# Expert-visit pipeline regrouped from single visits to pairs, across weight loads, tensor, scalar and vector engines

A Trainium2 kernel in raw Bass, reviewed for correctness before it was run.

## The reference

~~~python
import functools
import jax, jax.numpy as jnp
from jax import lax
import numpy as np
D_MODEL = 1024
BATCH = 1
SEQ = 512
DEPTH = 1
DEC_BATCH = 8
DEC_SEQ = 8
PAST_LEN = 4096
PAGE_SIZE = 128
CONV_CH = D_MODEL // 2
CONV_WIDTH = 31
N_HEADS = 8
HEAD_DIM = (D_MODEL // 2) // N_HEADS
ATT_W = N_HEADS * HEAD_DIM
N_IDX_HEADS = 8
IDX_DIM = 64
IDX_TOPK_MAX = 256
Q_BLOCK = 128
N_GROUPS = 4
EXPERTS_PER_GROUP = 8
N_EXPERTS = N_GROUPS * EXPERTS_PER_GROUP
TOP_K_IN_GROUP = 2
D_EXPERT = D_MODEL // 4
PLE_DIM = 256
LN_EPS = 1e-5
DEEPNORM_ALPHA = (2.0 * DEPTH) ** 0.25
DEEPNORM_BETA = (8.0 * DEPTH) ** -0.25
IDX_SCALE = (N_IDX_HEADS * IDX_DIM) ** -0.5
IN_SIZES = (CONV_CH, CONV_CH, ATT_W, ATT_W, ATT_W, N_IDX_HEADS * IDX_DIM, IDX_DIM, N_IDX_HEADS, D_MODEL, D_MODEL)
IN_COLS = sum(IN_SIZES)
IN_SPLITS = tuple(int(c) for c in np.cumsum(IN_SIZES)[:-1])
kernel_name = 'hybrid_conv_dsa_hmoe_deepnorm_step'
def layer_norm(x, g, b):
    xf = x.astype(jnp.float32)
    mu = jnp.mean(xf, axis=-1, keepdims=True)
    var = jnp.mean(jnp.square(xf - mu), axis=-1, keepdims=True)
    y = (xf - mu) * lax.rsqrt(var + LN_EPS) * g.astype(jnp.float32) + b.astype(jnp.float32)
    return y.astype(x.dtype)
def causal_depthwise_conv(buf, w, b):
    y = lax.conv_general_dilated(buf, w[:, None, :].astype(buf.dtype), window_strides=(1,), padding='VALID',
                                 dimension_numbers=('NWC', 'WIO', 'NWC'), feature_group_count=buf.shape[-1])
    return y + b
def indexer_scores(qi, wi, ki):
    s = jax.nn.relu(jnp.einsum('bqhd,bsd->bqhs', qi, ki).astype(jnp.float32))
    return jnp.einsum('bqhs,bqh->bqs', s, wi.astype(jnp.float32)) * IDX_SCALE
def select_keys(scores, q_pos, topk):
    key_pos = jnp.arange(scores.shape[-1])
    admissible = key_pos[None, None, :] <= q_pos[None, :, None]
    masked = jnp.where(admissible, scores, -jnp.inf)
    _, idx = lax.top_k(masked, topk)
    valid = idx <= q_pos[None, :, None]
    return idx, valid
def gather_rows(a, idx):
    return jax.vmap(lambda ab, ib: ab[ib])(a, idx)
def attend_selected(q, kg, vg, valid):
    logits = jnp.einsum('bqhd,bqkhd->bqhk', q, kg).astype(jnp.float32) * (HEAD_DIM ** -0.5)
    logits = jnp.where(valid[:, :, None, :], logits, -jnp.inf)
    p = jax.nn.softmax(logits, axis=-1).astype(vg.dtype)
    return jnp.einsum('bqhk,bqkhd->bqhd', p, vg)
def sparse_attention_prompt(q, k, v, qi, ki, wi):
    B, T = q.shape[0], q.shape[1]
    qblk = min(Q_BLOCK, T)
    nb = T // qblk
    topk = min(IDX_TOPK_MAX, T // 4)
    def blockify(a):
        return jnp.moveaxis(a.reshape((B, nb, qblk) + a.shape[2:]), 1, 0)
    def one_block(args):
        q_b, qi_b, wi_b, start = args
        q_pos = start + jnp.arange(qblk)
        idx, valid = select_keys(indexer_scores(qi_b, wi_b, ki), q_pos, topk)
        return attend_selected(q_b, gather_rows(k, idx), gather_rows(v, idx), valid)
    starts = jnp.arange(nb) * qblk
    out = lax.map(one_block, (blockify(q), blockify(qi), blockify(wi), starts))
    return jnp.moveaxis(out, 0, 1).reshape(q.shape)
def sparse_attention_sample(q, k_new, v_new, qi, ki_new, wi, cache_k, cache_v, cache_kidx, page_table, layer):
    B, T = q.shape[0], q.shape[1]
    page = cache_k.shape[2]
    past = page_table.shape[1] * page
    ki_past = cache_kidx[layer, page_table].reshape(B, past, IDX_DIM)
    ki_all = jnp.concatenate([ki_past, ki_new.astype(ki_past.dtype)], axis=1)
    q_pos = past + jnp.arange(T)
    topk = min(IDX_TOPK_MAX, (past + T) // 4)
    idx, valid = select_keys(indexer_scores(qi, wi, ki_all), q_pos, topk)
    is_past = idx < past
    pidx = jnp.minimum(idx, past - 1)
    phys = jnp.take_along_axis(page_table, (pidx // page).reshape(B, -1), axis=1).reshape(pidx.shape)
    off = pidx % page
    nidx = jnp.clip(idx - past, 0, T - 1)
    sel = is_past[..., None, None]
    kg = jnp.where(sel, cache_k[layer, phys, off], gather_rows(k_new, nidx))
    vg = jnp.where(sel, cache_v[layer, phys, off], gather_rows(v_new, nidx))
    return attend_selected(q, kg, vg, valid)
def token_mixing(h, conv_prefix, attend_fn, w_in, b_gate, conv_w, conv_b, lnc_g, lnc_b, w_conv_out, w_attn_out, w_o):
    B, T, _ = h.shape
    a_glu, b_glu, q, k, v, qi, ki, wi, g_c, g_a = jnp.split(h @ w_in, IN_SPLITS, axis=-1)
    glu = a_glu * jax.nn.sigmoid(b_glu)
    buf = jnp.concatenate([conv_prefix.astype(glu.dtype), glu], axis=1)
    c = jax.nn.silu(layer_norm(causal_depthwise_conv(buf, conv_w, conv_b), lnc_g, lnc_b))
    conv_branch = c @ w_conv_out
    q = q.reshape(B, T, N_HEADS, HEAD_DIM)
    k = k.reshape(B, T, N_HEADS, HEAD_DIM)
    v = v.reshape(B, T, N_HEADS, HEAD_DIM)
    qi = qi.reshape(B, T, N_IDX_HEADS, IDX_DIM)
    o = attend_fn(q, k, v, qi, ki, wi)
    attn_branch = o.reshape(B, T, ATT_W) @ w_attn_out
    gc = jax.nn.sigmoid(g_c + b_gate[:D_MODEL])
    ga = jax.nn.sigmoid(g_a + b_gate[D_MODEL:])
    mix = (gc * conv_branch + ga * attn_branch) @ w_o
    return mix, k, v, ki, buf[:, -(CONV_WIDTH - 1):]
def hier_moe(x, w_rg, b_rg, w_re, b_re, w_eg, w_eu, w_ed):
    N = x.shape[0]
    gl = (x @ w_rg).astype(jnp.float32) + b_rg.astype(jnp.float32)
    pg = jax.nn.softmax(gl, axis=-1)
    grp = jnp.argmax(gl, axis=-1)
    el = ((x @ w_re).astype(jnp.float32) + b_re.astype(jnp.float32)).reshape(N, N_GROUPS, EXPERTS_PER_GROUP)
    el_g = jnp.take_along_axis(el, grp[:, None, None], axis=1)[:, 0]
    top_p, top_i = lax.top_k(jax.nn.softmax(el_g, axis=-1), TOP_K_IN_GROUP)
    top_p = top_p / jnp.sum(top_p, axis=-1, keepdims=True)
    gate = jnp.take_along_axis(pg, grp[:, None], axis=1) * top_p
    eid = grp[:, None] * EXPERTS_PER_GROUP + top_i
    combine = jnp.sum(jax.nn.one_hot(eid, N_EXPERTS, dtype=jnp.float32) * gate[..., None], axis=1)
    hg = jnp.einsum('nd,edf->nef', x, w_eg)
    hu = jnp.einsum('nd,edf->nef', x, w_eu)
    hidden = jax.nn.silu(hg) * hu * combine[..., None].astype(x.dtype)
    return jnp.einsum('nef,efd->nd', hidden, w_ed)
def channel_stage(x1, p, w_rg, b_rg, w_re, b_re, w_eg, w_eu, w_ed, w_pg, w_pp, ln2_g, ln2_b):
    B, T, D = x1.shape
    ffn = hier_moe(x1.reshape(B * T, D), w_rg, b_rg, w_re, b_re, w_eg, w_eu, w_ed).reshape(B, T, D)
    ple = jax.nn.sigmoid(x1 @ w_pg) * (p @ w_pp)
    return layer_norm(DEEPNORM_ALPHA * x1 + ffn + ple, ln2_g, ln2_b)
def setup_inputs(seed: int = 0) -> dict:
    key = jax.random.key(seed)
    ks = jax.random.split(key, 40)
    f32 = jnp.float32
    def nrm(i, shape, scale):
        return jax.random.normal(ks[i], shape, f32) * scale
    n_pages = PAST_LEN // PAGE_SIZE
    n_used = DEC_BATCH * n_pages
    n_pool = n_used + max(1, n_used // 4)
    page_table = jax.random.permutation(ks[0], n_pool)[:n_used].reshape(DEC_BATCH, n_pages).astype(jnp.int32)
    L = DEPTH
    return {
        'x_prompt': nrm(1, (BATCH, SEQ, D_MODEL), 1.0),
        'x_sample': nrm(2, (DEC_BATCH, DEC_SEQ, D_MODEL), 1.0),
        'cache_k': nrm(3, (L, n_pool, PAGE_SIZE, N_HEADS, HEAD_DIM), 1.0),
        'cache_v': nrm(4, (L, n_pool, PAGE_SIZE, N_HEADS, HEAD_DIM), 1.0),
        'cache_kidx': nrm(5, (L, n_pool, PAGE_SIZE, IDX_DIM), 1.0),
        'state_conv': nrm(6, (L, DEC_BATCH, CONV_WIDTH - 1, CONV_CH), 0.5),
        'page_table': page_table,
        'p_prompt': nrm(7, (L, BATCH, SEQ, PLE_DIM), 1.0),
        'p_sample': nrm(8, (L, DEC_BATCH, DEC_SEQ, PLE_DIM), 1.0),
        'ln0_g': 1.0 + nrm(9, (D_MODEL,), 0.02),
        'ln0_b': nrm(10, (D_MODEL,), 0.02),
        'w_in': nrm(11, (L, D_MODEL, IN_COLS), D_MODEL ** -0.5),
        'b_gate': nrm(12, (L, 2 * D_MODEL), 0.1),
        'conv_w': nrm(13, (L, CONV_WIDTH, CONV_CH), CONV_WIDTH ** -0.5),
        'conv_b': nrm(14, (L, CONV_CH), 0.02),
        'lnc_g': 1.0 + nrm(15, (L, CONV_CH), 0.02),
        'lnc_b': nrm(16, (L, CONV_CH), 0.02),
        'w_conv_out': nrm(17, (L, CONV_CH, D_MODEL), CONV_CH ** -0.5),
        'w_attn_out': nrm(18, (L, ATT_W, D_MODEL), ATT_W ** -0.5),
        'w_o': nrm(19, (L, D_MODEL, D_MODEL), DEEPNORM_BETA * D_MODEL ** -0.5),
        'ln1_g': 1.0 + nrm(20, (L, D_MODEL), 0.02),
        'ln1_b': nrm(21, (L, D_MODEL), 0.02),
        'w_rg': nrm(22, (L, D_MODEL, N_GROUPS), D_MODEL ** -0.5),
        'b_rg': nrm(23, (L, N_GROUPS), 0.01),
        'w_re': nrm(24, (L, D_MODEL, N_EXPERTS), D_MODEL ** -0.5),
        'b_re': nrm(25, (L, N_EXPERTS), 0.01),
        'w_eg': nrm(26, (L, N_EXPERTS, D_MODEL, D_EXPERT), D_MODEL ** -0.5),
        'w_eu': nrm(27, (L, N_EXPERTS, D_MODEL, D_EXPERT), D_MODEL ** -0.5),
        'w_ed': nrm(28, (L, N_EXPERTS, D_EXPERT, D_MODEL), DEEPNORM_BETA * D_EXPERT ** -0.5),
        'w_pg': nrm(29, (L, D_MODEL, D_MODEL), D_MODEL ** -0.5),
        'w_pp': nrm(30, (L, PLE_DIM, D_MODEL), DEEPNORM_BETA * PLE_DIM ** -0.5),
        'ln2_g': 1.0 + nrm(31, (L, D_MODEL), 0.02),
        'ln2_b': nrm(32, (L, D_MODEL), 0.02),
    }
def reference(x_prompt, x_sample, cache_k, cache_v, cache_kidx, state_conv, page_table, p_prompt, p_sample,
              ln0_g, ln0_b, w_in, b_gate, conv_w, conv_b, lnc_g, lnc_b, w_conv_out, w_attn_out, w_o,
              ln1_g, ln1_b, w_rg, b_rg, w_re, b_re, w_eg, w_eu, w_ed, w_pg, w_pp, ln2_g, ln2_b):
    hp = layer_norm(x_prompt, ln0_g, ln0_b)
    hs = layer_norm(x_sample, ln0_g, ln0_b)
    kp_l, vp_l, kip_l, cp_l = [], [], [], []
    ks_l, vs_l, kis_l, cs_l = [], [], [], []
    for l in range(DEPTH):
        mix_w = (w_in[l], b_gate[l], conv_w[l], conv_b[l], lnc_g[l], lnc_b[l], w_conv_out[l], w_attn_out[l], w_o[l])
        ffn_w = (w_rg[l], b_rg[l], w_re[l], b_re[l], w_eg[l], w_eu[l], w_ed[l], w_pg[l], w_pp[l], ln2_g[l], ln2_b[l])
        zero_prefix = jnp.zeros((hp.shape[0], CONV_WIDTH - 1, CONV_CH), hp.dtype)
        mix_p, k_p, v_p, ki_p, c_p = token_mixing(hp, zero_prefix, sparse_attention_prompt, *mix_w)
        x1p = layer_norm(DEEPNORM_ALPHA * hp + mix_p, ln1_g[l], ln1_b[l])
        hp = channel_stage(x1p, p_prompt[l], *ffn_w)
        sample_attend = functools.partial(sparse_attention_sample, cache_k=cache_k, cache_v=cache_v,
                                          cache_kidx=cache_kidx, page_table=page_table, layer=l)
        mix_s, k_s, v_s, ki_s, c_s = token_mixing(hs, state_conv[l], sample_attend, *mix_w)
        x1s = layer_norm(DEEPNORM_ALPHA * hs + mix_s, ln1_g[l], ln1_b[l])
        hs = channel_stage(x1s, p_sample[l], *ffn_w)
        kp_l.append(k_p); vp_l.append(v_p); kip_l.append(ki_p); cp_l.append(c_p)
        ks_l.append(k_s); vs_l.append(v_s); kis_l.append(ki_s); cs_l.append(c_s)
    new_k_prompt = jnp.stack(kp_l)
    new_v_prompt = jnp.stack(vp_l)
    new_kidx_prompt = jnp.stack(kip_l)
    new_conv_prompt = jnp.stack(cp_l)
    new_k_sample = jnp.stack(ks_l)
    new_v_sample = jnp.stack(vs_l)
    new_kidx_sample = jnp.stack(kis_l)
    new_conv_sample = jnp.stack(cs_l)
    return (hp, hs, new_k_prompt, new_v_prompt, new_kidx_prompt, new_conv_prompt,
            new_k_sample, new_v_sample, new_kidx_sample, new_conv_sample)
_drawn_inputs = setup_inputs
def setup_inputs(seed=0):
    import zlib
    import numpy as np
    out = dict(_drawn_inputs(seed))
    spreads = {}
    factors = {'b_gate': 5.451,
     'conv_b': 4.188,
     'lnc_g': 7.607,
     'lnc_b': 8.0,
     'b_rg': 32.265,
     'b_re': 6.689,
     'ln2_g': 24.126,
     'ln2_b': 22.912,
     'cache_k': 3.455,
     'cache_kidx': 2.823}
    for name, (base, spread) in spreads.items():
        noise = np.random.default_rng([zlib.crc32(name.encode()), seed]).standard_normal(out[name].shape)
        drawn = base * np.exp(spread * noise) if base else spread * noise
        out[name] = __import__('jax').numpy.asarray(drawn.astype(out[name].dtype))
    for name, factor in factors.items():
        out[name] = (out[name] * factor).astype(out[name].dtype)
    return out
~~~

## The kernel before

This version passed the check below.

Parts that the change does not touch are left out, as marked.

~~~python
from contextlib import ExitStack
import numpy as np
import concourse.bass as bass
from concourse import mybir
F32 = mybir.dt.float32
I32 = mybir.dt.int32
U32 = mybir.dt.uint32
ALU = mybir.AluOpType
ACT = mybir.ActivationFunctionType
AX = mybir.AxisListType
P = 128
D = 1024
KC = D // P
NP = 512
NB, NQ = 8, 8
NS = NB * NQ
N = NP + NS
HN = N // 2
PT = NP // P
TILES = [(t * P, P) for t in range(PT)] + [(NP, NS)]
NT = len(TILES)
H, HD = 8, 64
CC = H * HD // P
CW = 31
PRE = CW - 1
PAGES, PG, NPOOL = 32, 128, 320
PAST = PAGES * PG
HALF = PAST // 2
WORK = HALF + NQ // 2
TOPS = 256
TOPP = 128
NG, EG, NE, F = 4, 8, 32, 256
FC = F // P
PLE = 256
EPS = 1e-5
GQ = 4
NGR = NS // GQ
KEYS = TOPS + NS
ALPHA = 2.0 ** 0.25
ISC = float((H * HD) ** -0.5)
ASC = float(HD ** -0.5)
NEG = -3.0e38
TAKEN = -3.3e38
CUT = -3.2e38
FAR = -1.0e30
C_A, C_B, C_Q, C_K, C_V, C_QI, C_KI, C_GC, C_GA = 0, 512, 1024, 1536, 2048, 2560, 3072, 3144, 4168
GW = 256
WSLOTS = 3
RING = 4
TR = 4
KXS = 6
KXP = 8
BLK = 32
NSLOT = 6
NVISIT = (2 * N + NE * (BLK - 1)) // BLK
NBLK = -(-NVISIT // 2)
NLIST = 2 * NBLK
XR = 5
XEARLY = 3
YR = 8
NOWHERE = 999
def visit_blocks():
    lengths = [len(range(j, NVISIT, NSLOT)) for j in range(NSLOT)]
    return [sum(lengths[:q % NSLOT]) + q // NSLOT for q in range(NVISIT)] + [NOWHERE] * (NLIST - NVISIT)
VISITS = visit_blocks()
assert sorted(VISITS)[:NVISIT] == list(range(NVISIT)) and NVISIT * BLK >= 2 * N + NE * (BLK - 1)
def constants():
    i = np.arange(P)
# ... lines 69 to 97 left out
CONST, CCOL = constants()
UNITS = PT * H
PCONV = 2
SHARED = 12
TAPS = [CW] * PCONV + [SHARED, 0]
ADDS = sum(n - 1 for n in TAPS if n)
GATES = [[("gcP", g, c), ("gcS", g, c)] for g in range(4) for c in range(2)]
BY_VECTOR = 8
MICRO = ("T", "KQ", "QK", "EX", "PT", "PV", "OS", "croot", "lroot")
# ... lines 107 to 144 left out
TENSOR = {"T": 1.2, "KQ": 0.0, "QK": 3.2, "EX": 0.0, "PT": 0.8, "PV": 3.1, "OS": 1.0}
SCALAR = {"ncS": 0.7, "ncP": 0.7, "gcP": 0.5, "gcS": 0.5, "gaP": 0.5, "gaS": 0.5, "cv": 0.7, "cn": 3.7, "pv": 0.3, "cbP": 0.5, "cbS": 0.5, "abP": 0.7, "oT": 0.4, "abS": 0.4, "abT": 0.4,
          "T": 1.15, "EX": 0.72, "PT": 0.5, "croot": 0.25}
VECTOR = {"cstat": 1.2, "cnorm": 0.8, "csilu": 0.8, "cbP": 0.45, "cbS": 0.45, "abP": 1.5, "abT": 0.9, "osum": 0.8, "max": 1.1, "sum": 0.2, "om": 0.8, "KQ": 2.3, "weigh": 0.5, "conv": 1.03, "bias": 0.4}
ENDING = [("abP", 0, 0), ("oT",), ("abP", 0, 1), ("abS", 0), ("abP", 1, 0), ("abT", 0), ("abP", 1, 1),
          ("abP", 2, 0), ("abS", 1), ("abP", 2, 1), ("abT", 1), ("abP", 3, 0), ("abP", 3, 1)]
def merged(picks):
# ... lines 152 to 164 left out
    def vector(job, ready):
        nonlocal dve
        while waiting and dve + vector_time(waiting[0]) <= ready + 0.4:
            aside()
        dve = max(dve, ready + HOP) + vector_time(job)
# ... lines 170 to 185 left out
    def released(job):
        kind, a = job[0], job[1:]
        t = pe
        if kind not in MICRO and len(ring) >= RING:
            t = max(t, act_end[ring[-RING]])
        if kind in ("T", "KQ"):
# ... lines 192 to 201 left out
        elif kind == "qk":
            wait = pending(lambda j: j[0] == "bias" and j[1] <= a[0] // H)
            t = max(t, dve + wait - 1.0) if wait else t
        elif kind == "pt":
            t = max(t, dve_end[("weigh", a[0])])
        elif kind == "pv":
            t = max(t, act_end[("pt", a[0] + 1)])
        elif kind == "cv" and a[0] == 0:
            t = max(t, dve + pending(lambda j: j[0] == "conv"))
        elif kind == "cn":
# ... lines 212 to 225 left out
    def blocked(job):
        if job[0] in ("T", "KQ") and job[1]:
            return ("QK", job[1] - 1) not in pe_end
        if job[0] == "QK":
# ... lines 230 to 232 left out
        old, following = slots[-TR], slots[1 - TR]
        if job[0] in ("cbP", "cbS", "abP") and following[0] == "qk" and ("weigh", following[1]) not in dve_end:
            return True
        return old[0] == "qk" and ("pt", old[1]) not in pe_end
    def scalar(ready, took, needs=None):
        nonlocal act, table
        if needs and needs != table:
            table = needs
            took += TABLE
        act = max(act, ready + HOP) + took
        return act
    def put(job):
# ... lines 245 to 252 left out
        begin = start(job)
        took = 1.6 if kind == "QK" and a[0] >= BY_VECTOR else TENSOR[kind] if kind in TENSOR else cost(job)
        if begin - pe > 1.2:
            slow = begin + 3.0
        pe = pe_end[job] = begin + took + (min(took, (slow - begin) / 2) if begin < slow else 0.0)
        if kind not in MICRO:
            ring.append(job)
        ready = pe
        if kind in ("pi", "qk", "cbP", "cbS", "abP", "abT"):
            if len(slots) >= 4:
                old = slots[-4]
                ready = max(ready, pe_end[("pt", old[1])] if old[0] == "qk" and ("pt", old[1]) in pe_end else dve_end.get(old, 0.0))
            slots.append(job)
        if kind in ("pi", "qk", "pt"):
# ... lines 267 to 278 left out
        elif kind == "qk":
            u = a[0]
            settle(lambda j: j[0] == "bias" and j[1] <= u // H)
            vector(("unit", u), done)
            for v in [u - 1] * (u > 0) + [u] * (u == UNITS - 1):
# ... lines 284 to 289 left out
        elif kind in ("QK", "PT", "PV"):
            ready = {"QK": pe, "PT": act_end.get(("EX", a[0])), "PV": pe}[kind]
            vector(({"QK": "max", "PT": "sum", "PV": "om"}[kind], a[0]), ready)
        if kind in ("QK", "PV") and a[0] + 1 < NGR:
            gather(a[0] + 1, kind == "QK", pe)
    gather(0, True, 0.0)
    gather(0, False, 0.0)
    while any(streams.values()):
        half = bool(jobs) and jobs[-1][0] == "qk" and jobs[-1][1] % 2 == 0
        if streams["prompt"] and blocked(streams["prompt"][0]):
            turn = streams["prompt"].index(("pt", slots[-TR][1]))
            kept = [job for job in streams["prompt"][:turn] if job[0] == "qk"]
            streams["prompt"][:turn + 1] = [job for job in streams["prompt"][:turn + 1] if job[0] != "qk"] + kept
        free = [k for k in streams if streams[k] and not blocked(streams[k][0])]
        if half and "prompt" in free:
            pick = "prompt"
        else:
# ... lines 307 to 311 left out
HOP, GATHER, LANDING, TABLE = 0.12, 2.62, 3.5, 1.28
PICKS = ("pbpbpkkkpkppppspsbspppskppkpkksspspbsppppskkpkpkpsssbbskskkkpsppspspsbppskpkkpkbsppspspbsbksbkkkbpss"
         "spppsbkpskkbksppsppbspsppbkbpskkksppsppspbsppkppksppkkbbpspsppppspkkppskbspppbkpspppsppkpsppbkspspps"
         "pkbpkpbbsskpbkkbsbspkbbsbsksbkbsbksbbkbsssbkskkbsbskbsksbksbsbkkbsskskbsbksbkbsssbsbsbs")
STREAM = {"s": "sample", "p": "prompt", "b": "branch", "k": "keys"}
ATTENTION, VJOBS = merged([STREAM[k] for k in PICKS])[1:]
WO_ORDER = (0, 3, 1, 2)
# ... lines 319 to 360 left out
JOBS = schedule()
RINGED = [j for j in JOBS if j[0] not in MICRO]
NUM = {j: n for n, j in enumerate(RINGED)}
TURN = {}
# ... lines 365 to 369 left out
TKINDS = ("pi", "qk", "cbP", "cbS", "abP", "abT", "wo", "woS", "pg", "pgS", "pp")
PAIRED = [("woS", 0), ("woS", 1), ("pgS", 0), ("pgS", 1)]
TNUM = {}
# ... lines 373 to 375 left out
TJOBS = list(TNUM)
LATE = {j: n for n, j in enumerate(j for j in TJOBS if j[0] in ("wo", "woS", "pg", "pgS", "pp"))}
TAKEN_AT = {}
# ... lines 379 to 381 left out
LN_ORDER = [PT] + list(range(PT))
WGROUPS = ([(C_KI, 72, ("kw", PT), ("kw", PT - 1)), (C_QI, GW, ("qiS", 0), ("qiP", 0, 1)), (C_QI + GW, GW, ("qiT", 0), ("qiP", 1, 1))]
# ... lines 384 to 392 left out
LAST_USE = [NUM[group[3]] for group in WGROUPS]
assert LAST_USE == sorted(LAST_USE)
GROUP_OF = {}
# ... lines 396 to 398 left out
WKINDS = ("qiP", "kiP", "kw", "bP", "bS", "aP", "aS", "kP", "kS", "qP", "qS", "v", "gcP", "gcS", "gaP", "gaS",
# ... lines 400 to 407 left out
CHUNKS = [(0, 80), (80, 160), (160, 224), (224, TOPS)]
MAP_AT = {0: 8, 1: 34, 2: 60}
GATED_AT = {1: 20, 2: 48}
AWAY = ((16.0, 27.0), (79.0, 90.0), (143.0, 152.0))
CLEN = PRE + NP + NB * (PRE + NQ) - PRE
PRODUCTS = {}
_beside = RINGED[NUM[("bP", 0, 1)]:NUM[GATES[3][0]]]
def beside_pool(t):
    return t - sum(min(max(t - a, 0.0), b - a) for a, b in AWAY)
_pace = beside_pool(sum(cost(_j) for _j in _beside)) / (sum(TAPS) + 0.5)
_n, _at = 0, 0.0
for _j in _beside:
    _at += cost(_j)
    _upto = min(int(beside_pool(_at) / _pace), sum(TAPS))
    PRODUCTS[_j] = range(_n, _upto)
    _n = _upto
assert _n == sum(TAPS)
GROUP_AT = {g[2]: n for n, g in enumerate(WGROUPS)}
PG0 = GROUP_AT[("pg", 0, 0)]
ROOT_BEFORE = {("kxT", 0, 0, 0): 0, ("sc", 0, 0, 0): 1, ("sc", 0, 0, 2): 2, ("sc", 0, 1, 0): 3, ("sc", 0, 1, 2): 4}
# ... lines 428 to 438 left out
QUERIES_BEFORE = query_loads()
# ... lines 440 to 442 left out
def program(nc, I, O, S):
    ctx = ExitStack()
    with ctx:
        KB = 256
        arena = ctx.enter_context(nc.sbuf_tensor("arena", [P, 207 * KB + 128], F32))
# ... lines 448 to 463 left out
        def sem(name):
            return ctx.enter_context(nc.semaphore(name))
        cst = take(CONST.shape[1])
        C = {k: cst[:, a:a + n] for k, (a, n) in CCOL.items()}
# ... lines 468 to 569 left out
        ESIZE = 3 * KC * F
        w_at = x_at - WSLOTS * KC * GW
        assert ht_at + KC * N == w_at and ht_at + 2 * ESIZE >= x_at
        late_at = lng_at + ESIZE
        eset = [view(at, (ESIZE,)) for at in (q_at, q_at + ESIZE, ht_at + 2 * ESIZE, ht_at, ht_at + ESIZE, lng_at)]
# ... lines 575 to 587 left out
        slist = rd(NLIST).bitcast(I32)
        glist = rd(NBLK).bitcast(I32)
        ys_at = late_at + 2 * NLIST + NBLK
        rd(2, 512)
        ys = [view(at + 256 * i, (256,)) for at in (ys_at, ys_at + 512, tbuf_at + NT * 2 * P, ki_at + NT * D + 18 * P) for i in range(2)]
# ... lines 593 to 613 left out
        blocks = rc(4, NE)
        turns = rd(NSLOT + NLIST)
        again = rd(NLIST)
        slots = rd(2, NT).bitcast(I32)
        pairid = rd(2, NT).bitcast(I32)
        plist = rd(NLIST)
        prows = rd(NBLK)
        both_parts = rd(2, BLK)
        beside = rc(2, GW)
# ... lines 623 to 634 left out
        PS = [ctx.enter_context(nc.psum_tensor(f"ps{i}", [P, 512], F32)) for i in range(8)]
# ... lines 636 to 709 left out
        first_in = sem("first_in")
        up_in = [sem(f"up_in{i}") for i in range(NSLOT)]
        down_in = [sem(f"down_in{i}") for i in range(NSLOT)]
        xg_in = [sem(f"xg_in{i}") for i in range(XR)]
        xt_full = sem("xt_full")
# ... lines 715 to 737 left out
        def _(sp):
# ... lines 739 to 782 left out
            UP = 2 * KC * F
            asked = {}
            def load_up(q):
                if q >= NSLOT:
                    sp.wait_ge(u_full, q - NSLOT + 1)
                asked[q] = sp.value_load(widx[0:1, q:q + 1], min_val=0, max_val=2 * NE)
                sp.dma_start(eset[q % NSLOT][:, 0:UP], experts[bass.ds(asked[q] % NE, 1), :, 0:UP],
                             cond=(asked[q] < NE)).then_inc(up_in[q % NSLOT], 16)
            def load_down(q):
                if q >= NSLOT:
                    sp.wait_ge(y_full, q - NSLOT + 1)
                sp.dma_start(eset[q % NSLOT][:, UP:], experts[bass.ds(asked[q] % NE, 1), :, UP:],
                             cond=(asked[q] < NE)).then_inc(down_in[q % NSLOT], 16)
            for n in range(WSLOTS, len(WGROUPS)):
                for k in QUERIES_BEFORE[n]:
# ... lines 798 to 809 left out
                if WGROUPS[n][2] == ("pg", 0, 0):
                    sp.wait_ge(taken, TAKEN_AT[("abP", 3, 1)])
                    sp.wait_ge(st_out, 32 * NT)
                    sp.dma_start(lng1, I["ln1_g"].rearrange("(a d) -> a d", a=1).to_broadcast([P, D])).then_inc(ln_in, 16)
                    sp.dma_start(lnb1, I["ln1_b"].rearrange("(a d) -> a d", a=1).to_broadcast([P, D])).then_inc(ln_in, 16)
                    sp.dma_start(wr, I["w_r"].rearrange("(p k) c -> p k c", k=KC)).then_inc(wr_in, 16)
                    sp.dma_start(br, I["b_r"].rearrange("(a d) -> a d", a=1).to_broadcast([P, NG + NE])).then_inc(wr_in, 16)
                    sp.dma_start(pairid, I["pairid"]).then_inc(wr_in, 16)
                    for t in range(PT - 1):
                        sp.wait_ge(x1_ready, t + 1)
                        sp.dma_start(S["x1"][t * P:t * P + P, :], hres[:, t, :]).then_inc(x1_out, 16)
                    for m in range(n, n + WSLOTS):
                        load_w(m)
                    for t in range(PT - 1, NT):
                        at, rows = TILES[t]
                        sp.wait_ge(x1_ready, t + 1)
                        sp.dma_start(S["x1"][at:at + rows, :], hres[0:rows, t, :]).then_inc(x1_out, 16)
                    sp.wait_ge(full, after("woS", 1))
                    sp.dma_start(eset[0], I["w_ex"][0:P, :]).then_inc(first_in, 16)
                if n == len(WGROUPS) - 1:
                    sp.wait_ge(table_ready, 1)
                    sp.wait_ge(full, after("pT", NT - 1))
                    sp.wait_ge(first_in, 16)
                    for q in range(3):
                        load_up(q)
                        load_down(q)
                if not PG0 <= n < PG0 + WSLOTS:
                    load_w(n)
            load_up(3)
            sp.wait_ge(full, after("pp", 2, NT - 1))
            load_down(3)
            sp.wait_ge(full, after("pp", 3, NT - 1))
            load_up(4)
            load_down(4)
            sp.wait_ge(taken, TAKEN_AT[("pp", 3, NT - 1)])
            load_up(NSLOT - 1)
            load_down(NSLOT - 1)
            for q in range(NSLOT, NVISIT):
                load_up(q)
                if q > NSLOT:
                    load_down(q - 1)
            load_down(NVISIT - 1)
            def load_y(t):
                at, rows = TILES[t]
                sp.dma_start(ytok[0:rows, t].rearrange("p j d -> p (j d)"),
                             S["ypair"].rearrange("(n j) d -> n (j d)", j=2)[at:at + rows, :]).then_inc(yt_in[t], 16)
            sp.wait_ge(y_full, (NVISIT - 3) // NSLOT * NSLOT + 3)
            sp.dma_start(lng2, I["ln2_g"].rearrange("(a d) -> a d", a=1).to_broadcast([P, D])).then_inc(ln2_in, 16)
            sp.dma_start(lnb2, I["ln2_b"].rearrange("(a d) -> a d", a=1).to_broadcast([P, D])).then_inc(ln2_in, 16)
            sp.wait_ge(y_full, NVISIT)
            for i in range(YR):
                sp.wait_ge(y_out[i], 16 * ((NVISIT - i + YR - 1) // YR))
            for t in range(NT):
                load_y(t)
            for t in range(NT):
                at, rows = TILES[t]
                sp.wait_ge(y_ready, t + 1)
                sp.dma_start(O["y_p"][at:at + rows, :] if t < PT else O["y_s"], hres[0:rows, t, :]).then_inc(out_done, 16)
            sp.wait_ge(out_done, 16 * NT)
            sp.wait_ge(stdone, 16)
            sp.wait_ge(nc_out, 16 * (NB + 1))
            for t in range(2):
                sp.wait_ge(h_out[t], 16 * (3 - t))
            sp.wait_ge(kt_out[0], 48)
            sp.wait_ge(kt_out[1], 32)
        @block.gpsimd
        def _(pl):
            nc.gpsimd.memset(bias, 0.0).then_inc(vpad_ready, 1)
            nc.gpsimd.memset(qz, 0.0).then_inc(qz_clear, 1)
            pl.wait_ge(pages_in, 16)
            src = I["cache_kidx"].rearrange("a (j r) d -> (a j) (r d)", j=KXP)
            for i in range(2):
                for j in range(KXP):
                    m = i * KXP + j
                    if i == 0:
                        nc.gpsimd.tensor_scalar(kxi[:, :, j], pgi, KXP, j, ALU.mult, ALU.add).then_inc(kxi_ready, 1)
                        pl.wait_ge(kxi_ready, j + 1)
                    if m >= KXS:
                        o = m - KXS
# ... lines 889 to 986 left out
            for p in range(XEARLY, XR):
                gather(p)
            for q in range(NVISIT):
                if q and q % 2 == 0 and q // 2 + XR - 1 < NBLK:
                    gather(q // 2 + XR - 1)
                scatter(q)
        @block.tensor
        def _(pe):
# ... lines 995 to 999 left out
            def group(job):
                if job in GROUP_AT:
                    n = GROUP_AT[job]
                    pe.wait_ge(w_in_[n % WSLOTS], 16 * (n // WSLOTS + 1))
                if job[0] in WKINDS and job[:2] != ("wo", 3):
                    group.slot = group_of(job) % WSLOTS
            def weights(c0, c1):
# ... lines 1007 to 1105 left out
            for job in JOBS:
# ... lines 1107 to 1250 left out
                elif kind == "rank":
                    pe.wait_ge(member_ready, 1)
                    for t in range(NT + 1):
                        out = ps[:, t * NE:(t + 1) * NE]
                        for u in range(min(t + 1, NT)):
                            rows = TILES[u][1]
                            lhs = C["before"] if u == t else C["ones"]
                            mm = nc.tensor.matmul(out, lhs[0:rows, :], member[0:rows, 2, u, :], start=(u == 0), stop=(u == min(t, NT - 1)))
                elif kind == "x1T":
                    t, s = a
# ... lines 1261 to 1355 left out
                mm.then_inc(full, 1)
            def turn(p):
                pe.wait_ge(xg_in[p % XR], 16 * (p // XR + 1))
                if p >= 2:
# ... lines 1360 to 1362 left out
                mm.then_inc(xt_full, 1)
            def up_part(q, part):
                p, sub = divmod(q, 2)
                if part == 0:
                    pe.wait_ge(xt_drained, p + 1)
                    if q >= 2:
                        pe.wait_ge(pre_ready, q - 1)
                    pe.wait_ge(up_in[q % NSLOT], 16 * (q // NSLOT + 1))
                w = up_weights(eset[q % NSLOT])
                for j in (2 * part, 2 * part + 1):
                    for h in range(2):
                        for half in range(2):
                            r = 64 * half + BLK * h
                            mm = nc.tensor.matmul(PS[2 + q % 2][r:r + BLK, 0:F], xT[:, p % 3, j, 64 * h + BLK * sub:64 * h + BLK * sub + BLK],
                                                  w[:, 4 * h + j, half, :], start=(j == 0), stop=(j == 3))
                if part == 1:
                    mm.then_inc(u_full, 1)
            def fold(q):
                pe.wait_ge(pre_ready, q + 1)
                if q >= 2:
                    pe.wait_ge(ht_ready, q - 1)
                for i in range(2):
                    mm = nc.tensor.matmul(PS[4 + 3 * (q % 2)][:, 64 * i:64 * i + 64], pre[:, q % 2, i * P:(i + 1) * P], both_parts.rearrange("p a r -> p (a r)"),
                                          start=True, stop=True)
                mm.then_inc(ht_full, 1)
            def down(q):
                w = down_weights(eset[q % NSLOT])
                pe.wait_ge(down_in[q % NSLOT], 16 * (q // NSLOT + 1))
                pe.wait_ge(ht_ready, q + 1)
                if q >= 2:
                    pe.wait_ge(y_act, q - 1)
                for c in range(FC):
                    for quarter in range(4):
                        mm = nc.tensor.matmul(PS[5 + q % 2][BLK * quarter:BLK * quarter + BLK, 0:D // 4], hidT[:, q % 2, c, :],
                                              w[:, c, quarter * (D // 4):(quarter + 1) * (D // 4)], start=(c == 0), stop=(c == FC - 1))
                mm.then_inc(y_full, 1)
            pe.wait_ge(drained, len(RINGED))
            pe.wait_ge(glist_ready, 1)
            turn(0)
            for q in range(NVISIT):
                up_part(q, 0)
                if q:
                    fold(q - 1)
                up_part(q, 1)
                if q % 2 == 0 and q // 2 + 1 < NBLK:
                    turn(q // 2 + 1)
                if q:
                    down(q - 1)
            fold(NVISIT - 1)
            down(NVISIT - 1)
            def residual(t):
                rows = TILES[t][1]
                if t == NT - 1:
                    pe.wait_ge(y_ready, 1)
                for half in range(2):
                    nc.tensor.matmul(PS[(2 * t + half) % 8][0:rows, :], ident[0:rows, 0:rows], hres[0:rows, t, half * 512:(half + 1) * 512],
                                     start=True, stop=False)
            def expert_rows(t):
                rows = TILES[t][1]
                pe.wait_ge(yt_in[t], 16)
                for half in range(2):
                    for j in range(2):
                        mm = nc.tensor.matmul(PS[(2 * t + half) % 8][0:rows, :], spot[0:rows, t, j, 0:rows],
                                              ytok[0:rows, t, j, half * 512:(half + 1) * 512], start=False, stop=(j == 1))
                mm.then_inc(sum_full, 1)
            pe.wait_ge(spot_ready, 2 * NT)
            pe.wait_ge(taken, TAKEN_AT[("pp", 3, NT - 1)])
            pe.wait_ge(ht_ready, NVISIT)
            pe.wait_ge(y_act, NVISIT)
            for t in range(NT - 1):
                residual(t)
            for t in range(NT):
                if t == NT - 1:
                    residual(t)
                expert_rows(t)
        @block.scalar
        def _(act):
            act.dma_start(vec_rows[0:34, 0, :], I["cvec"]).then_inc(vec_in, 16)
            act.dma_start(vec_rows[0:16, 1, 0:P], I["b_gate"].rearrange("(r c) -> r c", c=P)).then_inc(vec_in, 16)
            cp = ACT.Copy
            def root(n, rows):
                act.wait_ge(var_ready, n + 1)
                nc.scalar.activation(mv[0:rows, 3:4], mv[0:rows, 2:3], ACT.Sqrt).then_inc(root_ready, 1)
            def hand_over(job, width, rows=P, func=cp, scale=1.0):
                i = TNUM[job] - (2 * TR if job in LATE else TR)
                if i >= 0:
                    old = TJOBS[i]
# ... lines 1450 to 1454 left out
            def conv_product(m):
# ... lines 1456 to 1464 left out
                else:
                    k = c * (CW - 1) + w - 1
                    if k >= 3:
                        act.wait_ge(conv_add, k - 2)
                    if c and w <= 3:
                        act.wait_ge(conv_ready, c)
                    nc.scalar.activation(prod[:, k % 3, 0:CLEN], glu[:, c, w:w + CLEN], cp, scale=tap).then_inc(prod_ready, 1)
# ... lines 1472 to 1498 left out
            for job in JOBS:
# ... lines 1500 to 1674 left out
                ins.then_inc(drained, 1)
                if kind == "rt" and a[0] == NT - 1:
                    for n_ in range(2):
                        act.wait_ge(router_ready, n_ + 2)
                        v = r1[:, :, 0:NG] if n_ == 0 else r2[:, :, 0:EG]
                        nc.scalar.activation(v, v, ACT.Exp).then_inc(rexp_done, 1)
                if kind == "qk" and a[0] >= 1:
                    exponentials(a[0] - 1)
                if kind == "qk" and a[0] == UNITS - 1:
                    exponentials(UNITS - 1)
                if kind == "ncP":
# ... lines 1686 to 1692 left out
                for m in PRODUCTS.get(job, ()):
                    conv_product(m)
                if kind == "kw":
                    act.wait_ge(drained, n + 1)
                    dst = O["kidx_p"][at:at + rows, :] if a[0] < PT else O["kidx_s"]
                    act.dma_start(dst, kw[0:rows, a[0], 0:64]).then_inc(st_out, 16)
                if kind == "ktok":
                    at = TILES[t][0]
                    act.wait_ge(drained, n + 1)
                    dst = O["k_p"][at:at + rows, :] if t < PT else O["k_s"]
                    act.dma_start(dst, ktok[0:rows, t % 2, :]).then_inc(kt_out[t % 2], 16)
                if kind == "qtok":
                    act.wait_ge(drained, n + 1)
                    act.dma_start(S["q"], score[0:NS, :]).then_inc(q_out, 16)
                if kind == "v" and a[0] == 1:
                    at, rows = TILES[a[1]]
                    act.wait_ge(drained, n + 1)
                    act.dma_start(O["v_p"][at:at + rows, :], vtok[0:rows, a[1], :]).then_inc(st_out, 16)
                if kind == "vS":
                    act.wait_ge(drained, n + 1)
                    act.dma_start(O["v_s"], vtok[0:NS, PT, :]).then_inc(st_out, 16)
            def pre_act(q):
                act.wait_ge(u_full, q + 1)
                if q >= 2:
                    act.wait_ge(ht_full, q - 1)
                nc.scalar.activation(pre[:, q % 2, :], PS[2 + q % 2][:, 0:F], cp).then_inc(pre_ready, 1)
            def sigmoid_act(q):
                act.wait_ge(ht_full, q + 1)
                if q:
                    act.wait_ge(a_done, q)
                nc.scalar.activation(sig.rearrange("p c r -> p (c r)"), PS[4 + 3 * (q % 2)][:, 0:2 * BLK], ACT.Sigmoid).then_inc(s_done, 1)
            def rows_act(q):
                act.wait_ge(y_full, q + 1)
                if q >= YR:
                    act.wait_ge(y_out[q % YR], 16 * (q // YR))
                nc.scalar.activation(ys[q % YR], PS[5 + q % 2][:, 0:D // 4], cp).then_inc(y_act, 1)
            act.wait_ge(glist_ready, 1)
            for q in range(NVISIT):
                pre_act(q)
                if q:
                    rows_act(q - 1)
                sigmoid_act(q)
            rows_act(NVISIT - 1)
            for t in range(NT):
                rows = TILES[t][1]
                act.wait_ge(spread_ready, t + 1)
                nc.scalar.activation(um[0:rows, t % 4, 3:4], um[0:rows, t % 4, 2:3], ACT.Sqrt).then_inc(deviation_ready, 1)
        @block.vector
        def _(dve):
            steps = [0]
            def step(ins):
                steps[0] += 1
                ins.then_inc(norm_step, 1)
                dve.wait_ge(norm_step, steps[0])
            def entry_norm(t):
                rows = TILES[LN_ORDER[t]][1]
                x, h = xt[0:rows, t % 2, :], ht[0:rows, t, :]
                dve.wait_ge(x_in[t % 2], 16 * (t // 2 + 1))
                nc.vector.bn_stats(st[0:rows, 0, :], x[:, 0:512])
                step(nc.vector.bn_stats(st[0:rows, 1, :], x[:, 512:1024]))
                step(nc.vector.bn_aggr(mv[0:rows, 0:2], st[0:rows]))
                nc.vector.tensor_scalar(mv[0:rows, 2:3], mv[0:rows, 1:2], EPS, None, ALU.add).then_inc(var_ready, 1)
                dve.wait_ge(root_ready, t + 1)
                step(nc.vector.reciprocal(mv[0:rows, 2:3], mv[0:rows, 3:4]))
                step(nc.vector.tensor_scalar(h, x, mv[0:rows, 0:1], mv[0:rows, 2:3], ALU.subtract, ALU.mult))
                if t == 0:
                    dve.wait_ge(norm_in, 32)
                step(nc.vector.tensor_tensor(h, h, lng[0:rows], ALU.mult))
                nc.vector.tensor_tensor(h, h, lnb[0:rows], ALU.add).then_inc(h_ready, 1)
            entry_norm(0)
            dve.wait_ge(ident_in, 16)
            dve.wait_ge(const_in, 16)
            dve.wait_ge(drained, after("kw", PT))
            nc.vector.tensor_tensor(zsel[0:NS, :].rearrange("p (a h q) -> p a h q", a=2, h=H),
                                    C["qsel"][0:NS, :].rearrange("p (a h q) -> p a h q", a=2, h=H),
                                    kw[0:NS, NT - 1, 64:72].unsqueeze(1).unsqueeze(3).to_broadcast([NS, 2, H, NQ]),
                                    ALU.mult).then_inc(z_ready, 1)
            dve.wait_ge(drained, after("wcol"))
            for b in range(NB):
                nc.vector.tensor_scalar(w2[:, b, :], C["w2mask"][:, b * 32:(b + 1) * 32], wcol[:, b:b + 1], None,
# ... lines 1773 to 1780 left out
            L = [lst[:, i, :] for i in range(8)]
            V = nc.vector
# ... lines 1783 to 1863 left out
            def conv_tap(c, w):
                if w == TAPS[c]:
                    dve.wait_ge(glu_ready, 1 + 3 * c + 3)
                if w and w == TAPS[c]:
                    dve.wait_ge(conv_ready, c + 1)
                    dve.wait_ge(conv_add, ADDS)
# ... lines 1870 to 2024 left out
            def first(out, x, m, n, t1):
                step(V.tensor_tensor(t1, x, spread(m, n), ALU.is_equal))
                step(V.scalar_tensor_tensor(t1, t1, -float(n), along(n), ALU.mult, ALU.add))
                step(V.tensor_reduce(out, t1, AX.X, ALU.min))
                step(V.tensor_scalar(out, out, float(n), None, ALU.add))
            step(V.tensor_tensor(rl, rl, br.unsqueeze(1).to_broadcast([P, NT, NG + NE]), ALU.add))
# ... lines 2031 to 2088 left out
            def blocks_and_slots():
# ... lines 2090 to 2097 left out
                V.memset(turns[:, 0:1], 0.0)
                V.memset(turns[:, 1:NSLOT], -1.0)
                V.tensor_tensor(base, incl, nb, ALU.subtract)
                step(V.tensor_tensor(cmp_, C["visit"].unsqueeze(2).to_broadcast([P, NLIST, NE]),
                                     incl.unsqueeze(1).to_broadcast([P, NLIST, NE]), ALU.is_ge))
                now, last = turns[:, NSLOT:], turns[:, 0:NLIST]
                step(V.tensor_reduce(now, cmp_, AX.X, ALU.add))
                step(V.tensor_tensor(again, now, last, ALU.is_equal))
# ... lines 2106 to 2124 left out
            def token_lists():
                dve.wait_ge(plist_full, 1)
                step(V.tensor_scalar(slist, PS[4][:, 0:NLIST], float(2 * N), None, ALU.add))
                for strip in range(4):
                    r = slice(BLK * strip, BLK * strip + BLK)
                    step(V.tensor_scalar(glist[r], slist[r, strip % 2::2], 1, None, ALU.logical_shift_right))
                step(V.tensor_copy(plist, slist))
                step(V.tensor_copy(prows, glist))
                V.tensor_scalar(slist, plist, 4.0, C["strip"], ALU.mult, ALU.add)
                one = ident.rearrange("p (a b r) -> p a b r", a=2, b=2)
                step(V.tensor_tensor(both_parts, one[:, :, 0, :], one[:, :, 1, :], ALU.add))
                V.tensor_scalar(glist, prows, 2.0, C["par"], ALU.mult, ALU.add).then_inc(glist_ready, 1)
            for pair in range(2):
                if pair:
                    blocks_and_slots()
                ple_gate(2 * pair)
                if pair:
                    token_lists()
                ple_gate(2 * pair + 1)
                ple_add(2 * pair)
                ple_add(2 * pair + 1)
            def xt_dve(p):
                dve.wait_ge(xt_full, p + 1)
                if p >= 3:
                    dve.wait_ge(u_full, 2 * (p - 2))
                V.tensor_copy(xT[:, p % 3].rearrange("p j r -> p (j r)"), PS[p % 2][:, :]).then_inc(xt_drained, 1)
            def hid_dve(q):
                got = PS[4 + 3 * (q % 2)]
                dve.wait_ge(s_done, q + 1)
                V.tensor_tensor(act_.rearrange("p c r -> p (c r)"), sig.rearrange("p c r -> p (c r)"), got[:, 0:2 * BLK],
                                ALU.mult).then_inc(a_done, 1)
                dve.wait_ge(a_done, q + 1)
                if q >= 2:
                    dve.wait_ge(y_full, q - 1)
                V.tensor_tensor(hidT[:, q % 2].rearrange("p c r -> p (c r)"), act_.rearrange("p c r -> p (c r)"), got[:, 2 * BLK:4 * BLK],
                                ALU.mult).then_inc(ht_ready, 1)
            xt_dve(0)
            for q in range(NVISIT):
                if q:
                    hid_dve(q - 1)
                if q % 2 == 0 and q // 2 + 1 < NBLK:
                    xt_dve(q // 2 + 1)
                if 16 <= q < 16 + NT:
                    t = q - 16
                    for j in range(2):
                        V.tensor_scalar(spot[:, t, j, :], ident, gate[:, t, j:j + 1], None, ALU.mult).then_inc(spot_ready, 1)
            hid_dve(NVISIT - 1)
            dve.wait_ge(ln2_in, 32)
            def sum_moments(t):
                rows = TILES[t][1]
                m = um[0:rows, t % 4]
                dve.wait_ge(sum_full, t + 1)
                for half in range(2):
                    ins = V.bn_stats(st[0:rows, half, :], PS[(2 * t + half) % 8][0:rows, :])
                step(ins)
                step(V.bn_aggr(m[:, 0:2], st[0:rows]))
                V.tensor_scalar(m[:, 2:3], m[:, 1:2], EPS, None, ALU.add).then_inc(spread_ready, 1)
            def finish(t):
                rows = TILES[t][1]
                m = um[0:rows, t % 4]
                x = hres[0:rows, t, :]
                dve.wait_ge(deviation_ready, t + 1)
                V.reciprocal(m[:, 2:3], m[:, 3:4])
                for half in range(2):
                    c0, c1 = half * 512, half * 512 + 512
                    ins = V.scalar_tensor_tensor(x[:, c0:c1], PS[(2 * t + half) % 8][0:rows, :], m[:, 0:1], lng2[0:rows, c0:c1],
                                                 ALU.subtract, ALU.mult)
                step(ins)
                V.scalar_tensor_tensor(x, x, m[:, 2:3], lnb2[0:rows], ALU.mult, ALU.add).then_inc(y_ready, 1)
            for t in range(NT):
                sum_moments(t)
                if t:
                    finish(t - 1)
            finish(NT - 1)
def kernel(**inputs):
    import concourse.bacc as bacc
    from concourse.bass_utils import run_bass_kernel_spmd as run
    nc = bacc.Bacc("TRN2", target_bir_lowering=False, num_devices=1)
    g = {k: np.asarray(v) for k, v in inputs.items()}
    pt = g["page_table"]
    arrays = {
        "const": CONST,
        "x_prompt": g["x_prompt"][0], "x_sample": g["x_sample"].reshape(NS, D),
        "cache_kv": np.concatenate([g["cache_k"][0].reshape(NPOOL * PG, H * HD), g["cache_v"][0].reshape(NPOOL * PG, H * HD)], 1),
        "cache_kidx": g["cache_kidx"][0], "state": g["state_conv"][0].reshape(NB * PRE, 512),
        "pt_rows": np.tile(np.repeat(pt, NQ, 0), (2, 1)), "pt_cols": pt.reshape(2, P).T,
# ... lines 2211 to 2225 left out
    I = {k: nc.dram_tensor("in_" + k, v.shape, mybir.dt.from_np(v.dtype), kind="ExternalInput").ap() for k, v in arrays.items()}
# ... lines 2227 to 2229 left out
    O = {k: nc.dram_tensor("out_" + k, s, F32, kind="ExternalOutput").ap() for k, s in outs.items()}
    S = {"x1": nc.dram_tensor("scr_x1", [N, D], F32, kind="Internal").ap(),
         "ypair": nc.dram_tensor("scr_ypair", [2 * N, D], F32, kind="Internal").ap(),
         "h": nc.dram_tensor("scr_h", [N, D], F32, kind="Internal").ap(),
         "q": nc.dram_tensor("scr_q", [NS, H * HD], F32, kind="Internal").ap()}
# ... lines 2235 to 2243 left out
~~~

## The change

The expert stage runs 67 visits of 32 token rows, and two consecutive visits share one gathered 128-row block. The change walks this stage by pairs: both up-projections run back to back, then the two down-projections of the previous pair, then the two folds of the current pair, so the tensor engine has a longer stretch of work while the scalar and vector engines turn the hidden rows around. The transposes of gathered rows move one pair further ahead, and the weight loads, activations and routing-matrix writes follow the same order. The arithmetic of each visit is unchanged.

~~~diff
--- before.py
+++ after.py
@@ -843,13 +843,14 @@
             load_down(4)
             sp.wait_ge(taken, TAKEN_AT[("pp", 3, NT - 1)])
             load_up(NSLOT - 1)
             load_down(NSLOT - 1)
-            for q in range(NSLOT, NVISIT):
-                load_up(q)
-                if q > NSLOT:
-                    load_down(q - 1)
-            load_down(NVISIT - 1)
+            for p in range(NSLOT // 2, NBLK):
+                visits = range(2 * p, min(2 * p + 2, NVISIT))
+                for q in visits:
+                    load_up(q)
+                for q in visits:
+                    load_down(q)
             def load_y(t):
                 at, rows = TILES[t]
                 sp.dma_start(ytok[0:rows, t].rearrange("p j d -> p (j d)"),
                              S["ypair"].rearrange("(n j) d -> n (j d)", j=2)[at:at + rows, :]).then_inc(yt_in[t], 16)
@@ -1398,19 +1399,23 @@
                 mm.then_inc(y_full, 1)
             pe.wait_ge(drained, len(RINGED))
             pe.wait_ge(glist_ready, 1)
             turn(0)
-            for q in range(NVISIT):
-                up_part(q, 0)
-                if q:
-                    fold(q - 1)
-                up_part(q, 1)
-                if q % 2 == 0 and q // 2 + 1 < NBLK:
-                    turn(q // 2 + 1)
-                if q:
-                    down(q - 1)
-            fold(NVISIT - 1)
-            down(NVISIT - 1)
+            turn(1)
+            for p in range(NBLK):
+                visits = range(2 * p, min(2 * p + 2, NVISIT))
+                for q in visits:
+                    up_part(q, 0)
+                    up_part(q, 1)
+                if p:
+                    down(2 * p - 2)
+                    down(2 * p - 1)
+                for q in visits:
+                    fold(q)
+                if p + 2 < NBLK:
+                    turn(p + 2)
+            for q in visits:
+                down(q)
             def residual(t):
                 rows = TILES[t][1]
                 if t == NT - 1:
                     pe.wait_ge(y_ready, 1)
@@ -1726,14 +1731,19 @@
                 if q >= YR:
                     act.wait_ge(y_out[q % YR], 16 * (q // YR))
                 nc.scalar.activation(ys[q % YR], PS[5 + q % 2][:, 0:D // 4], cp).then_inc(y_act, 1)
             act.wait_ge(glist_ready, 1)
-            for q in range(NVISIT):
-                pre_act(q)
-                if q:
-                    rows_act(q - 1)
-                sigmoid_act(q)
-            rows_act(NVISIT - 1)
+            for p in range(NBLK):
+                visits = range(2 * p, min(2 * p + 2, NVISIT))
+                for q in visits:
+                    pre_act(q)
+                if p:
+                    rows_act(2 * p - 2)
+                    rows_act(2 * p - 1)
+                for q in visits:
+                    sigmoid_act(q)
+            for q in visits:
+                rows_act(q)
             for t in range(NT):
                 rows = TILES[t][1]
                 act.wait_ge(spread_ready, t + 1)
                 nc.scalar.activation(um[0:rows, t % 4, 3:4], um[0:rows, t % 4, 2:3], ACT.Sqrt).then_inc(deviation_ready, 1)
@@ -2158,18 +2168,18 @@
                     dve.wait_ge(y_full, q - 1)
                 V.tensor_tensor(hidT[:, q % 2].rearrange("p c r -> p (c r)"), act_.rearrange("p c r -> p (c r)"), got[:, 2 * BLK:4 * BLK],
                                 ALU.mult).then_inc(ht_ready, 1)
             xt_dve(0)
-            for q in range(NVISIT):
-                if q:
-                    hid_dve(q - 1)
-                if q % 2 == 0 and q // 2 + 1 < NBLK:
-                    xt_dve(q // 2 + 1)
-                if 16 <= q < 16 + NT:
-                    t = q - 16
+            xt_dve(1)
+            for p in range(NBLK):
+                for q in range(2 * p, min(2 * p + 2, NVISIT)):
+                    hid_dve(q)
+                if p + 2 < NBLK:
+                    xt_dve(p + 2)
+                if 8 <= p < 8 + NT:
+                    t = p - 8
                     for j in range(2):
                         V.tensor_scalar(spot[:, t, j, :], ident, gate[:, t, j:j + 1], None, ALU.mult).then_inc(spot_ready, 1)
-            hid_dve(NVISIT - 1)
             dve.wait_ge(ln2_in, 32)
             def sum_moments(t):
                 rows = TILES[t][1]
                 m = um[0:rows, t % 4]
~~~

## The check

The check is the build for the chip, then a run in the instruction-level simulator with its race detector on. The run must end, and the outputs must be finite and agree with the reference within bounds. The ways it can end:

A. it passes
B. a data race: two accesses to the same memory (SBUF, PSUM or DRAM) that nothing orders, a PSUM bank conflict among them
C. a semaphore race: a wait that different increments can meet, or an increment or clear that is not ordered with a wait and can change what the wait sees
D. deadlock or hang: instructions wait on each other for ever, whether the build finds the cycle, the simulator stops, or the run times out
E. NaN or inf turns up in an output or on the way
F. wrong values: finite, but they differ from the reference by more than the check allows
G. a read of memory that was never written or still holds another tile's data, or an access out of bounds
H. the build refuses the kernel: no space, an operand or instruction that the hardware rules do not allow, or a check of the builder such as low-precision accumulation
I. the chip stops the program with an error

## The review, before the run

Sizes: N=576, NVISIT=67, NBLK=34, NSLOT=6. The last pair, p=33, holds only visit 66.

Write T=turn, U=up_part, F=fold, D=down, X=xt_dve, H=hid_dve, P/S/R=pre_act/sigmoid_act/rows_act. Block p on each engine is now:
- PE: U(2p) U(2p+1) D(2p-2) D(2p-1) F(2p) F(2p+1) T(p+2)
- ACT: P P R(2p-2) R(2p-1) S S
- DVE: H(2p) H(2p+1) X(p+2)

**Deadlock (highest risk).**
- U(2p) needs X(p), which sits in DVE block p-2. X(p) needs T(p), in PE block p-2.
- D(2p-2) needs H(2p-2), fed by S(2p-2) in block p-1. It also needs `y_act` at 2p-3, which is R(2p-4) in ACT block p-1.
- H(2p) waits for `y_full` at 2p-1, which is D(2p-2). PE issues that before F(2p), so no cycle forms.
- S(2p+1) waits for `a_done` at 2p+1, the first half of H(2p), which needs only S(2p).
- P(2p+1) waits for `ht_full` at 2p, which is F(2p-1) in block p-1.
- Start: T(0), T(1) and T(2) use the early gathers (XEARLY=3). X(0), X(1) and X(2) have no reuse wait.

**SP loads.** `load_down(2p)` waits for D(2p-6), and `load_down(2p+1)` for D(2p-5), both in PE block p-2. The next `load_up(2p+2)` sits behind them but is needed only in block p+1. Slot reuse stays guarded by `u_full` at q-5 and `y_full` at q-5. At most two `asked` values are live, as before.

**PSUM.**
- Banks 0/1: T(p+2) follows U(2p), which already waited for X(p), so the bank is drained whatever the omitted wait says.
- Banks 2/3: U(q) waits for `pre_ready` at q-1.
- Banks 4/7: F(q) waits for `ht_ready` at q-1, which covers both the sigmoid read and the vector reads.
- Banks 5/6: D(q) waits for `y_act` at q-1.
- The four U groups occupy four quadrants, and starting only at j==0 remains right.

**SBUF rings.**
- `xT` has three slots: X(p+2) waits for `u_full` at 2p, the last reader of pair p-1.
- `pre`: P(q) waits for F(q-2).
- `hidT`: H(q) waits for D(q-2).
- `sig` has one slot, guarded by `a_done`.
- `ys` is guarded by `y_out`. R(0) comes after H(0), hence after all earlier vector reads of `tbuf`.

**Vector order.** The H/X sequence is identical to before: X0 X1 H0 H1 X2 H2 H3 X3 and so on. Only the `spot` writes move, from q=16..20 to p=8..12. The count is still 2*NT=10. All `ys` and expert slots were already in use by visit 16, so the delay exposes no new overlay.

**Least trusted place.** T(1) now runs before U(0), so it no longer waits for X(0) and may overlap the last vector `ple_add` work. It writes bank 1 after `pe.wait_ge(drained, len(RINGED))`. The scalar engine raises `drained` for every ring job, and pg/pp results are listed in TKINDS, which pass through `hand_over`. T(0) already wrote bank 0 under exactly these waits. The omitted bodies leave a little doubt.

**Pool.** For p>=XR the omitted gather presumably waits for T(p-5). At q=2p' it fetches block p'+4, needing T(p'-1) from PE block p'-3. T(p+2) needs the gather issued after scatter(2p-5), whose R ran in ACT block p-2. There is no cycle.

**Tail.** At p=33: U66 D64 D65 F66, then `for q in visits` gives D66. ACT ends with R66 and DVE with H66. T(33) and X(33) occur at p=31. `u_full`, `ht_ready`, `y_full` and `y_act` all reach 67. The `lng2` load at `y_full` 63 still follows D62, the last use of slot 2. `residual` waits for `ht_ready` and `y_act` at 67, so all eight banks are free.

**Semaphores and numerics.** Each `up_in`/`down_in` slot has one load in flight, since reuse follows consumption. No value, operand shape or accumulation order changes.

Chances: A 92%, B 3%, C 0.5%, D 2%, E 0.3%, F 1%, G 0.7%, H 0.4%, I 0.1%.

Forecast: A

## The result

The version failed with a data race.

~~~text
RaceCondition: Single-core race (core 0)
WRITE(arena) without proper synchronization with prior op READ(arena) which is DVE instruction #1018, but this WRITE is only synchronized with DVE instructions through #1017.
Prior Instruction I-14750 : DVE TensorTensor wait:S[a_done]>=1 out=[dt.float32@arena_set+30152:[[53120, 128], [1, 64]]] in=[dt.float32@arena_set+30088:[[53120, 128], [1, 64]], dt.float32@ps4_set+64:[[512, 128], [1, 64]]] op=AluOpType.mult  update:S[ht_ready]++1
Current Instruction I-14752 : DVE TensorTensor wait:S[s_done]>=2 out=[dt.float32@arena_set+30088:[[53120, 128], [1, 64]]] in=[dt.float32@arena_set+30024:[[53120, 128], [1, 64]], dt.float32@ps7_set:[[512, 128], [1, 64]]] op=AluOpType.mult  update:S[a_done]++1
~~~

## The repair

A later version passed the same check. Against the failing version:

~~~diff
--- before.py
+++ after.py
@@ -2155,18 +2155,20 @@
                 ple_add(2 * pair + 1)
             def xt_dve(p):
                 dve.wait_ge(xt_full, p + 1)
                 if p >= 3:
                     dve.wait_ge(u_full, 2 * (p - 2))
                 V.tensor_copy(xT[:, p % 3].rearrange("p j r -> p (j r)"), PS[p % 2][:, :]).then_inc(xt_drained, 1)
             def hid_dve(q):
                 got = PS[4 + 3 * (q % 2)]
                 dve.wait_ge(s_done, q + 1)
+                if q:
+                    dve.wait_ge(ht_ready, q)
                 V.tensor_tensor(act_.rearrange("p c r -> p (c r)"), sig.rearrange("p c r -> p (c r)"), got[:, 0:2 * BLK],
                                 ALU.mult).then_inc(a_done, 1)
                 dve.wait_ge(a_done, q + 1)
                 if q >= 2:
                     dve.wait_ge(y_full, q - 1)
                 V.tensor_tensor(hidT[:, q % 2].rearrange("p c r -> p (c r)"), act_.rearrange("p c r -> p (c r)"), got[:, 2 * BLK:4 * BLK],
                                 ALU.mult).then_inc(ht_ready, 1)
             xt_dve(0)
             xt_dve(1)
~~~

## Why

The fault is a write-after-read race on `act_`, a buffer with a single slot. `hid_dve(q)` issues two vector multiplies. The first writes `act_` from `sig` and `got[:, 0:2 * BLK]` and raises `a_done`. The second reads `act_`, writes `hidT[:, q % 2]` and raises `ht_ready`. `act_` carries no `q` index, so the first multiply of one visit overwrites what the second multiply of the previous visit reads.

The message can be counted to visits. The prior instruction waits for `a_done` at 1, which is q+1 with q=0, and reads `ps4_set+64`, which is `got[:, 2 * BLK:4 * BLK]` of `PS[4]`. It is the second multiply of visit 0. The current one waits for `s_done` at 2, so q=1, reads `ps7_set` and writes `arena_set+30088`, the address the prior one reads.

Within `hid_dve`, nothing shown makes the first multiply wait for the previous second multiply. Before the change the order came indirectly through the tensor engine, and also through `rows_act(q - 1)` standing before `sigmoid_act(q)` on the scalar engine. Through the tensor engine:
- The loop ran `fold(q - 1)`, then `down(q - 1)`, so `down(0)` was issued before `fold(1)`.
- `down(0)` waits with `pe.wait_ge(ht_ready, q + 1)`, that is, until the second multiply of visit 0 is done.
- `fold(1)` raises `ht_full` to 2, `sigmoid_act(1)` waits for that and raises `s_done` to 2, and the first multiply of visit 1 waits for `s_done`.

The change breaks this chain with `for q in visits: fold(q)`, and the scalar one by placing both `sigmoid_act` calls of a pair ahead of its `rows_act` calls. Now `fold(0)` and `fold(1)` are issued back to back, and `down(0)` comes in the next block. `fold(1)` itself waits only for `pre_ready` at 2, since its `ht_ready` wait applies from q=2. `sigmoid_act(1)` also waits for `a_done` at 1, but that marks only the first multiply of visit 0. Hence the tool finds order through #1017 and not #1018; the match of #1017 to that first multiply is inferred from code order.

The same gap exists in every full pair. `fold(2p+1)` waits for `ht_ready` at 2p, which is visit 2p-1, while the needed value is 2p+1. Across pairs the order still holds: `down(2p-2)` and `down(2p-1)` precede `fold(2p)`, and `down(2p-1)` waits for `ht_ready` at 2p. So the first multiply of an even visit stays safe.

The repair adds `if q:` and `dve.wait_ge(ht_ready, q)` before the first multiply. `hid_dve` raises `ht_ready` once per visit, from the second multiply. The value q therefore means that visits 0 to q-1 have finished reading `act_`. This is a true completion order, not a silencing of the check. For even q it is redundant. It adds no cycle, because the awaited multiply stands earlier on the same engine and its own waits are unchanged.

The repaired version keeps the regrouped SP loads, the early `turn(1)` and `xt_dve(1)`, the scalar order and the moved `spot` writes, and it passes. Apart from the scalar order, those lines are not at fault. A second slot for `act_`, as `hidT` has, was not run.

The failing run printed one race only and does not show whether any value was wrong.

## On a chip

Nothing shown settles whether a chip would give wrong values. The Trainium skill's VectorE page reports stale data between consecutive Vector operations without a semaphore, but for a read after a write; here a later write follows an earlier read in the same in-order queue, and harm would need that write to overtake the read, which is not measured there.

## The review in hindsight

The section "SBUF rings" went through `xT`, `pre`, `hidT`, `sig` and `ys` and left out `act_`. Yet `hid_dve`, printed in full just above the changed lines, writes and reads `act_` with no `q % 2`, so it had one slot to account for.

The section "Vector order" then closed the subject with "The H/X sequence is identical to before". That is true of the order of issue on the vector engine, but it does not show that the order of completion is kept. The completion order had come from the tensor engine's `down(q - 1)` standing before the next `fold`, and also from the scalar engine's `rows_act(q - 1)` standing before `sigmoid_act(q)`, and both engines were reordered.

The needed fact stood in the review itself: "`sigmoid_act`"'s condition appears there as "`a_done` at 2p+1, the first half of H(2p), which needs only S(2p)". It was used to exclude a deadlock, and `a_done` again to clear `sig`, but neither was applied to `act_`. Asking what admits the first multiply of visit 1 would have given `s_done` at 2, then `ht_full` at 2 and `a_done` at 1, and none of these includes the second multiply of visit 0.

The least trusted place was put at `turn(1)` and bank 1, where the run raised nothing.

## What to carry to other kernels

When a loop is regrouped, list every buffer inside the helper functions, including those whose text does not change, and for each buffer, with one slot or several, follow the waits from a slot's last reader to its next writer. An order that held only through another engine's program order can disappear when that engine is reordered, even if the reading and writing engine keeps its own sequence. Check which of several increments in a helper marks the end of the last read: here `a_done` came before it and `ht_ready` after it.
